# A change to a kernel

A Trainium2 kernel in raw Bass. Each change is traced through the code before it is run; then its result is given, and at the end why.

## The inputs

From the reference program:

~~~python
D_MODEL = 1024
BATCH = 1
SEQ = 512
DEPTH = 2
CHUNK = 64
N_MIXERS = 2
N_A = (DEPTH + 1) // 2
N_B = DEPTH // 2
N_HEADS_A = 16
HEAD_DIM_A = D_MODEL // N_HEADS_A
Q_BLOCK = 128
D_RNN = D_MODEL
N_BLOCKS_B = 8
BLOCK_B = D_RNN // N_BLOCKS_B
CONV_B = 4
LRU_C = 8.0
D_FF = 2816
CONV_F = 3
D_PLE = 256
LN_EPS = 1e-5
ALPHA = (2.0 * DEPTH) ** 0.25
BETA = (8.0 * DEPTH) ** -0.25
kernel_name = "fox_rglru_deepnorm_convffn_hybrid"
~~~

The reference program's inputs, by name, type and shape:

~~~text
x: float32 [1, 512, 1024]
p: float32 [2, 1, 512, 256]
a_w_in: float32 [1, 1024, 3088]
a_b_f: float32 [1, 16]
a_w_out: float32 [1, 1024, 1024]
b_w_in: float32 [1, 1024, 2048]
b_conv_w: float32 [1, 4, 1024]
b_conv_b: float32 [1, 1024]
b_w_a: float32 [1, 8, 128, 128]
b_b_a: float32 [1, 8, 128]
b_w_i: float32 [1, 8, 128, 128]
b_b_i: float32 [1, 8, 128]
b_lam: float32 [1, 1024]
b_w_out: float32 [1, 1024, 1024]
f_w_up: float32 [2, 1024, 5632]
f_conv_w: float32 [2, 3, 5632]
f_conv_b: float32 [2, 5632]
f_w_down: float32 [2, 2816, 1024]
ln1_g: float32 [2, 1024]
ln1_b: float32 [2, 1024]
ln2_g: float32 [2, 1024]
ln2_b: float32 [2, 1024]
ple_w: float32 [2, 256, 1024]
ple_gate_w: float32 [2, 1024, 1024]
ple_gate_b: float32 [2, 1024]
~~~

## The kernel

This version passes the check below. Parts that the changes do not touch are left out, as marked.

~~~python
from contextlib import ExitStack
import concourse.bass as bass
from concourse import mybir
F32 = mybir.dt.float32
F32R = mybir.dt.float32r
BF16 = mybir.dt.bfloat16
ALU = mybir.AluOpType
ACT = mybir.ActivationFunctionType
AX_X = mybir.AxisListType.X
P = 128
SEQ = 512
D_MODEL = 1024
DEPTH = 2
# ... lines 14 to 18 left out
CONV_B = 4
LN_EPS = 1e-5
ALPHA = (2.0 * DEPTH) ** 0.25
KT = D_MODEL // P
FT = D_FF // P
PAIRS = HEADS // 2
PLE_TILES = D_PLE // P
QT = SEQ // P
UNIT = KT * P
ROW = SEQ * 4
DOWN_LAST = 3
# ... lines 30 to 35 stand in the diff
SECOND_AT = (0, 1, 5, 6, 6)
BLOCK_BANK = (2, 3, 4, 7, 1, 2, 3, 4)
# ... lines 38 to 43 stand in the diff
MASKED = -3.0e38
LOG1P_TERMS = [1.0 / (2 * n + 1) for n in range(9)]
COLS = {}
def _columns():
    at = 0
    for layer in range(DEPTH):
# ... lines 50 to 57 left out
N_COLS = _columns()
class Phase:
    def __init__(self, slots, iters, first, filled, split_lead, used_lead, split_first, used_first):
        self.slots, self.iters, self.first, self.filled = slots, iters, first, filled
        self.split_lead, self.used_lead, self.split_first, self.used_first = (
            split_lead, used_lead, split_first, used_first)
    def unit(self, i, r):
        return i * len(self.slots) + (self.first + r)
# ... lines 66 to 77 left out
def plan():
    ring, apart = [3, 0, 1, 2], [7, 4, 5, 6]
    want = [("qkv", [0, 1, 2], PAIRS)]
    for layer in range(DEPTH):
# ... lines 82 to 86 left out
    phases, first, filled = {}, 0, [0] * SLOTS
    last_split, last_used = [-SLOTS] * SLOTS, [-SLOTS] * SLOTS
    for name, slots, iters in want:
        last_used[SLOTS:] = [first - 1] * SLOTS
        split_lead, used_lead, split_first, used_first = [], [], [], []
        before, at = list(filled), first
# ... lines 93 to 101 left out
        phases[name] = Phase(slots, iters, first, before, split_lead, used_lead, split_first, used_first)
        first = at
    return phases
def hybrid_trunk_kernel(nc, xT, pT, w_square, w_down, w_forget, b_forget, w_lru, columns, outT):
    phases = plan()
    with ExitStack() as ctx:
        def sem(name):
            return ctx.enter_context(nc.semaphore(name))
# ... lines 110 to 113 left out
        def place(name, shape, dt, where=None):
            n = 4 if dt != BF16 else 2
            for k in shape[1:]:
                n *= k
            n = (n + 63) // 64 * 64
            where = at if where is None else where
            t = nc.alloc_sbuf_tensor_at(name, shape, dt, offset=where[0])
            where[0] += n
            assert where[0] <= start + size, name
            return t
        ident = place("ident", [P, P], F32)
        ident_bf = place("ident_bf", [P, P], BF16)
        mask_bf = place("mask_bf", [P, P], BF16)
# ... lines 127 to 131 left out
        x_hi = place("x_hi", [P, KT, SEQ], F32R)
        mix_lo_at = at[0]
        x_lo = place("x_lo", [P, KT, SEQ], F32R)
# ... lines 135 to 150 left out
        cols = place("cols", [P, N_COLS], F32, small)
# ... lines 152 to 156 left out
        in_hi = place("in_hi", [P, KT, SEQ], F32R, a)
        in_lo = place("in_lo", [P, KT, SEQ], F32R, a)
        b = list(a)
        a = [shared]
        far_hi = place("far_hi", [P, SLOTS, UNIT], F32R, a)
        far_lo = place("far_lo", [P, SLOTS, UNIT], F32R, a)
# ... lines 163 to 170 left out
        probs_t = place("probs_t", [P, 2, tri], F32, a)
        z_chan = place("z_chan", [P, SEQ], F32, a)
        fg = place("fg", [P, 6, QT * HEADS], F32, a)
        up_to = place("up_to", [P, SEQ], F32, a)
        c_rows = place("c_rows", [HEADS, 2, SEQ], F32R, a)
# ... lines 176 to 181 stand in the diff
        a = list(b)
        w_ai = place("w_ai", [P, KT, 2 * P], F32, a)
        emb_at = a[0]
        conv_x = place("conv_x", [P, 4, SEQ], F32, a)
        decay = place("decay", [P, 2, SEQ], F32, a)
# ... lines 187 to 190 left out
        emb = place("emb", [P, KT, SEQ], F32, a)
        banks = [ctx.enter_context(nc.psum_tensor(f"bank{n}", [P, SEQ], F32)) for n in range(8)]
        rows_dram = nc.dram_tensor("norm_rows", (DEPTH, 32, P), F32, kind="Internal").ap()
        c_dram = nc.dram_tensor("forget_rows", (HEADS, 2, SEQ), F32, kind="Internal").ap()
        unit_loaded = [sem(f"unit_loaded{s}") for s in range(SLOTS)]
        unit_split = sem("unit_split")
        unit_used = sem("unit_used")
# ... lines 198 to 204 stand in the diff
            sem(n) for n in ("fg_done", "fg_chan", "fg_turned", "fg_abs", "fg_exp", "fg_steps", "fg_summed",
                             "fg_rows"))
        fg_stored, row_loaded = sem("fg_stored"), sem("row_loaded")
        q_read, q_ready, kv_read, k_ready = sem("q_read"), sem("q_ready"), sem("kv_read"), sem("k_ready")
        vt_done, vt_read = sem("vt_done"), sem("vt_read")
        s_done, max_ready, exp_ready, probs_ready = (sem("s_done"), sem("max_ready"), sem("exp_ready"),
                                                     sem("probs_ready"))
        pt_done, pt_read, pv_done = sem("pt_done"), sem("pt_read"), sem("pv_done")
        o_read = sem("o_read")
        tile_read = {n: sem(f"{n}_read") for n in phases if n not in ("qkv", "rgx", "rgg")}
        flat_done, flat_read, flat_stored, rows_loaded = (
            sem(n) for n in ("flat_done", "flat_read", "flat_stored", "rows_loaded"))
        block_turned, x_tok_ready = sem("block_turned"), sem("x_tok_ready")
        sum_done, var_ready, dev_ready, norm_ready, turn_done, ln_hi, ln_lo, x_back = (
            sem(n) for n in ("sum_done", "var_ready", "dev_ready", "norm_ready", "turn_done", "ln_hi", "ln_lo",
                             "x_back"))
        conv_first, conv_done, gelu_done, h_ready, h_hi_ready, h_lo_ready = (
            sem(n) for n in ("conv_first", "conv_done", "gelu_done", "h_ready", "h_hi_ready", "h_lo_ready"))
        p_loaded, p_hi_ready, p_lo_ready, gated, emb_added = (
            sem(n) for n in ("p_loaded", "p_hi_ready", "p_lo_ready", "gated", "emb_added"))
        lru_w_loaded = sem("lru_w_loaded")
        lam_exp, lam_abs = sem("lam_exp"), sem("lam_abs")
        rg_first, rg_conv, rg_gates, rg_sig, rg_input, rg_sqrt, rg_state, rg_gelu, rg_y = (
# ... lines 228 to 234 stand in the diff
        def ln_bank(n, t, half):
            return banks[t + (half if n % 2 == 0 else 1 - half) * QT]
        def four(bank):
# ... lines 238 to 243 stand in the diff
                with engine.Fori(1, ph.iters) as i:
                    yield i
        def one(t, m):
# ... lines 247 to 253 stand in the diff
                if n == 0:
                    sp.wait_ge(flat_stored, 16)
                else:
                    sp.wait_ge(norm_ready, n * 2 * QT)
                src = rows_dram[n // 2, (n % 2) * 16:(n % 2) * 16 + 16, :].rearrange("a n -> (a n)")
                sp.dma_start(rows[:].rearrange("p a n -> p (a n)"),
                             src.partition_broadcast(P)).then_inc(rows_loaded, 16)
            square_first = 0
            for name, ph in phases.items():
                base, n, layer = square_first, len(ph.slots), int(name[-1]) if name[-1] in "01" else 0
                for i in rounds(sp, ph):
                    for r, place_at in enumerate(ph.slots):
                        if name == "qkv" and isinstance(i, int) and r == 0:
                            continue
                        s = place_at % SLOTS
                        sp.wait_ge(unit_split, ph.stage_free(i, r))
                        to = stage[:, s, :]
                        if name.startswith("down") or name.startswith("out"):
# ... lines 272 to 275 left out
                            to = to.rearrange("p (a n) -> p a n", a=4)
# ... lines 277 to 280 left out
                        else:
                            src = w_square[bass.ds(i * n + (base + r), 1), :, :].rearrange("a p n -> (a p) n")
                        sp.dma_start(to, src).then_inc(unit_loaded[s], 16)
# ... lines 284 to 287 left out
                if name == "gate0":
                    norm_rows(2)
                    sp.wait_ge(unit_used, phases["down0"].done(0, FT - 1))
                    sp.dma_start(w_ai[:], w_lru.rearrange("m p n -> p m n")).then_inc(lru_w_loaded, 16)
                if name == "rgg":
# ... lines 293 to 302 stand in the diff
            pool.memset(waiter[:], 0.0)
            pool.memset(ident[:], 1.0)
            pool.memset(ident_bf[:], 1.0)
            pool.memset(mask_bf[:], 0.0)
            pool.memset(up_to[:], 1.0)
# ... lines 308 to 310 left out
            for m in (ident, ident_bf):
# ... lines 312 to 315 left out
            pool.affine_select(out=mask_bf[:], in_=mask_bf[:], compare_op=ALU.is_ge, fill=MASKED, base=0,
                               pattern=[[-1, P]], channel_multiplier=1)
            pool.drain()
            pool.sem_inc(consts_set, 1)
            for ph in phases.values():
                for i in rounds(pool, ph):
                    for r, place_at in enumerate(ph.slots):
                        s = place_at % SLOTS
                        high, low = (w_hi, w_lo) if place_at < SLOTS else (far_hi, far_lo)
                        pool.wait_ge(unit_loaded[s], ph.fills(i, r) * 16)
                        pool.wait_ge(unit_used, ph.slot_free(i, r))
                        if not isinstance(i, int):
                            pool.tensor_tensor(waiter[:], waiter[:], waiter[:], ALU.mult)
# ... lines 329 to 333 left out
                        for c in range(0, UNIT, UNIT // PIECES):
                            to = slice(c, c + UNIT // PIECES)
# ... lines 336 to 339 left out
        def _(pe):
            pe.sem_inc(unit_used, SLOTS)
            def unit_ready(ph, i, r):
                pe.wait_ge(unit_split, ph.done(i, r))
            def three(out, s, c, m_hi, m_lo, first, last):
                pe.matmul(out, w_hi[:, s, c:c + P], m_hi, start=first, stop=False)
                pe.matmul(out, w_hi[:, s, c:c + P], m_lo, start=False, stop=False)
                return pe.matmul(out, w_lo[:, s, c:c + P], m_hi, start=False, stop=last)
            def whole_tile(ph, i, r, bank, hi, lo, beside={}):
                unit_ready(ph, i, r)
                for k in range(KT):
                    if k - 1 in beside:
                        beside[k - 1]()
                    mm = three(banks[bank][:], ph.slots[r] % SLOTS, k * P, hi[:, k, :], lo[:, k, :], k == 0, k == KT - 1)
                mm.then_inc(unit_used, 1)
# ... lines 355 to 361 left out
            def turn_tile(n, t, half):
                pe.wait_ge(norm_ready, low_of(n, t, half))
                for a in range(4):
                    mm = pe.transpose(ln_bank(n, t, half)[:, a * P:(a + 1) * P],
                                      x[:, 4 * half + a, t * P:(t + 1) * P], ident[:])
                mm.then_inc(turn_done, 1)
# ... lines 368 to 371 left out
            def forget(k):
                g = k % 4 * QUAD
                mm = pe.matmul(banks[5][g:g + QUAD, :], wf[:, k, :], x[:, k, :], start=(k < 4), stop=(k >= 4),
                               skip_group_check=True)
# ... lines 376 to 384 left out
            def sum_forget():
                pe.wait_ge(fg_steps, 1)
                for t in range(QT):
                    mm = pe.matmul(banks[7][0:HEADS, t * P:SEQ], fg[:, 5, t * HEADS:(t + 1) * HEADS],
                                   up_to[:, 0:SEQ - t * P], start=(t == 0), stop=(t == QT - 1),
                                   skip_group_check=True)
                mm.then_inc(fg_summed, 1)
            qkv = phases["qkv"]
            S_AT = [(3, 384), (4, 0), (3, 0), (2, 0)]
            def project(j, r, bank, beside={}):
                whole_tile(qkv, j, r, bank, in_hi, in_lo, beside)
            def scores(j, h):
                pe.wait_ge(exp_ready, j * 8 + (h * 4 + 1))
                if h == 0:
                    pe.wait_ge(q_ready, j + 1)
                    pe.wait_ge(k_ready, j + 1)
                    pe.wait_ge(row_loaded, j * 16 + 16)
                for t in (3, 2, 0, 1):
                    bank, c = S_AT[t]
                    w = (t + 1) * P
                    if h == 0 and bank == VALUE_BANK:
                        pe.wait_ge(kv_read, j * 2 + 2)
                    pe.matmul(banks[bank][:, c:c + w], q_a[0:HEAD_DIM + 2, h, t * P:(t + 1) * P],
# ... lines 408 to 414 stand in the diff
            def turn_probs(j, h, step):
                if step == 0:
                    pe.wait_ge(probs_ready, j * 2 + (h + 1))
                pe.wait_ge(pt_read, j * 6 + (h * 3 + max(step, 1)))
                for kt in ((0,), (1,), (2, 3))[step]:
                    bank, c = PT_AT[kt]
                    for t in range(kt, QT):
                        a0 = (t * (t + 1) // 2 + kt) * P
                        mm = pe.transpose(banks[bank][:, c + (t - kt) * P:c + (t - kt + 1) * P],
                                          probs[:, h, a0:a0 + P], ident[:])
                mm.then_inc(pt_done, 1)
            def sum_values(j, tiles):
                if tiles[0] == 0:
                    pe.wait_ge(vt_read, j + 1)
                for kt in tiles:
                    w, c0 = (QT - kt) * P, sum(QT - t for t in range(kt)) * P
                    pe.wait_ge(pt_read, j * 6 + (3 + min(kt, 2) + 2))
                    for h in range(2):
                        mm = pe.matmul(banks[7][h * HEAD_DIM:(h + 1) * HEAD_DIM, kt * P:SEQ],
                                       v_tok[:, kt, h * HEAD_DIM:(h + 1) * HEAD_DIM], probs_t[:, h, c0:c0 + w],
                                       start=(kt == 0), stop=(kt == QT - 1), skip_group_check=True)
# ... lines 436 to 443 left out
            def head(j, h, at):
# ... lines 445 to 447 left out
                beside = {}
                for k, step in zip(at, steps):
                    beside.setdefault(k, []).append(step)
                return {k: (lambda todo=todo: [step() for step in todo]) for k, todo in beside.items()}
# ... lines 452 to 455 left out
            def turn_columns():
                pe.wait_ge(cols_loaded, 16)
                for layer in range(DEPTH):
                    c = COLS["ln1_g", layer]
                    mm = pe.transpose(banks[6][0:32, P + layer * P:2 * P + layer * P], cols[:, c:c + 32], ident[:])
# ... lines 461 to 466 stand in the diff
                pe.wait_ge(x_loaded[n], 16)
                forget(2 * n)
                forget(2 * n + 1)
                for m in {0: (0, 1), 1: (2, 3), 2: (), 3: (4,)}[n]:
                    first_block(m)
            pe.wait_ge(first_high, 1)
            for k in range(KT):
                pe.wait_ge(x_hi_ready, k + 1)
                first_pass(w_hi, in_hi, k, first=(k == 0))
            turn_forget()
            unit_ready(qkv, 0, 0)
            for k in range(KT):
                first_pass(w_lo, in_hi, k)
            first_block(5)
            first_block(6)
            for k in range(KT):
                pe.wait_ge(x_lo_ready, k + 1)
                mm = first_pass(w_hi, in_lo, k, last=(k == KT - 1))
            mm.then_inc(unit_used, 1)
# ... lines 486 to 501 left out
            def out_step(layer, half, t, k):
                ph = phases[f"out{layer}"]
# ... lines 504 to 522 left out
            def finish_early_out():
                early_out_last = 3
                for k in range(KT - 1):
                    mm = out_step(0, 0, early_out_last, k)
                    if k % 2 == 1:
                        mm.then_inc(unit_used, 1)
                pe.wait_ge(mix_lo_ready, KT)
                for t in range(QT):
                    mm = out_step(0, 0, t, KT - 1)
                    mm.then_inc(sum_done if t < QT - 1 else unit_used, 1)
            def first_half_out():
                for k in range(KT):
                    if k % 2 == 0:
                        unit_ready(phases["out1"], 0, k // 2)
# ... lines 537 to 541 left out
                    if k % 2 == 1:
                        mm.then_inc(unit_used, 1)
            def second_half_out(layer, n):
                beside = {(2, 0): (0, 0), (2, 1): (0, 1), (3, 1): (1, 0), (3, 2): (1, 1)}
                for t in range(QT):
                    for k in range(KT):
                        if (t, k) in beside:
                            turn_tile(n, *beside[t, k])
                        if t == 0 and k % 2 == 0:
                            unit_ready(phases[f"out{layer}"], 0, 4 + k // 2)
                        mm = out_step(layer, 1, t, k)
                        if t == QT - 1 and k % 2 == 1:
                            mm.then_inc(unit_used, 1)
                    if t < QT - 1:
                        mm.then_inc(sum_done, 1)
                turn_tile(n, 2, 0)
# ... lines 558 to 564 stand in the diff
                        unit_ready(ph, 0, r)
                        bank_free(r)
                    pe.matmul(at_banks[r][:, at], w_hi[:, s, c:c + P], x_hi[:, k, at], start=(k == 0), stop=False,
                              skip_group_check=early > 0)
                    pe.matmul(at_banks[r][:, at], w_lo[:, s, c:c + P], x_hi[:, k, at], start=False, stop=False,
                              skip_group_check=early > 0)
                def low_step(k, r, at=None):
                    c, s, at = k * P, ph.slots[r] % SLOTS, cols_of(r) if at is None else at
                    return pe.matmul(at_banks[r][:, at], w_hi[:, s, c:c + P], x_lo[:, k, at], start=False,
                                     stop=(k == KT - 1), skip_group_check=early > 0)
                def finished(mm):
                    mm.then_inc(unit_used, 1)
# ... lines 577 to 587 stand in the diff
                        high_step(k, r)
                    if k in late_turns:
                        late_turns[k]()
                pe.wait_ge(ln_lo, low_of(n, QT - 1, 0))
                for k in range(4):
                    for r in range(3):
                        low_step(k, r)
                pe.wait_ge(ln_hi, low_of(n, QT - 1, 1))
                pe.wait_ge(ln_lo, low_of(n, QT - 1, 1))
                for r in range(3):
                    for k in range(4, KT):
                        high_step(k, r)
                        mm = low_step(k, r)
                    finished(mm)
                for k in range(KT):
                    high_step(k, 3)
                    mm = low_step(k, 3)
                finished(mm)
            def up_phase(layer):
                name, n = f"up{layer}", 2 * layer
                ph = phases[name]
                square_phase(name, n, banks[0:4], {0: lambda: turn_tile(n, 2, 1), 1: lambda: turn_tile(n, 3, 1)},
                             lambda r: pe.wait_ge(ln_lo, low_of(n, r, 0)), EARLY)
                with pe.Fori(1, ph.iters) as i:
                    for r in range(4):
                        pe.wait_ge(tile_read[name], i * 4 + (r - 3))
                        whole_tile(ph, i, r, r, x_hi, x_lo)
            def down_step(layer, half, t, k):
                ph = phases[f"down{layer}"]
# ... lines 617 to 619 left out
            def down_phase(layer, n):
                ph = phases[f"down{layer}"]
                together = FT - 2 * DOWN_LAST
                for half in range(2):
                    for k in range(FT if half == 0 else together):
# ... lines 625 to 632 left out
                        if k % 2 == 1:
                            mm.then_inc(unit_used, 1)
                beside = {(2, 2): (0, 0), (2, 4): (0, 1)}
                for t in range(QT):
                    for k in range(together, FT):
# ... lines 638 to 642 left out
                        if t == QT - 1 and k % 2 == 1:
                            mm.then_inc(unit_used, 1)
                    if t < QT - 1:
                        mm.then_inc(sum_done, 1)
            def ple_tile(layer, m):
                ph = phases[f"ple{layer}"]
# ... lines 649 to 651 left out
                if m < 4:
                    t, half = m // 2, m % 2
                    pe.wait_ge(x_back, low_of(layer, t, half))
                else:
                    pe.wait_ge(tile_read[f"ple{layer}"], m - 3)
                pe.wait_ge(p_lo_ready, (layer + 1) * 2)
                for k in range(PLE_TILES):
                    mm = three(banks[GATE_BANK[m % 4]][:], ph.slots[r] % SLOTS, (c * 2 + k) * P, p_hi[:, k, :],
                               p_lo[:, k, :], k == 0, k == 1)
                mm.then_inc(emb_done if c < 3 else unit_used, 1)
            def embed_and_turn(layer, n):
                ple_tile(layer, 0)
                turn_tile(n, 1, 0)
                turn_tile(n, 1, 1)
                for m in (1, 2, 3):
                    ple_tile(layer, m)
                turn_tile(n, 2, 0)
                turn_tile(n, 2, 1)
                for m in (4, 5, 6):
                    ple_tile(layer, m)
                turn_tile(n, 3, 0)
                ple_tile(layer, 7)
                turn_tile(n, 3, 1)
            def gate_phase(layer, n):
                name = f"gate{layer}"
                square_phase(name, n, [banks[b] for b in GATE_BANK], {},
                             lambda r: pe.wait_ge(tile_read[f"ple{layer}"], 5 + r))
                for r in range(4, 8):
                    pe.wait_ge(tile_read[name], r - 3)
# ... lines 681 to 687 stand in the diff
                    pe.wait_ge(x_back, low_of(0, QT - 1, 1))
                if m >= 4:
                    pe.wait_ge(x_tok_ready, KT + m - 3)
                turn_block(m, NEXT_BANK[m % 4])
            def rest_of_layer(layer):
# ... lines 693 to 702 left out
            def rg_gate_products(m):
# ... lines 704 to 707 left out
                bank = 2 + 2 * (m % 2)
                pe.matmul(banks[bank][:], w_ai[:, m, 0:P], conv_x[:, m % 4, :], start=True, stop=True)
# ... lines 710 to 713 left out
            pe.wait_ge(tile_read["gate0"], KT - 2)
            pe.wait_ge(x_lo_ready, KT + 1)
            rg_tile("rgx", 0, 0, {k: (lambda k=k: pe.wait_ge(x_lo_ready, KT + k + 2)) for k in range(KT - 1)})
            pe.wait_ge(tile_read["gate0"], KT)
# ... lines 718 to 738 left out
        def _(dve):
# ... lines 740 to 755 left out
            def summed(n, layer, half, t):
                ph = phases[f"out{layer}" if n % 2 == 0 else f"down{layer}"]
                if t < QT - 1:
                    dve.wait_ge(sum_done, (n * 2 + half) * (QT - 1) + t + 1)
                else:
                    dve.wait_ge(unit_used, ph.done(0, (half + 1) * len(ph.slots) // 2 - 1))
                bank = ln_bank(n, t, half)
# ... lines 763 to 766 left out
            def centred(n, t, half):
                bank = ln_bank(n, t, half)
# ... lines 769 to 771 left out
            def normed(n, t, half):
                bias = rows[:, 1, half * SEQ:(half + 1) * SEQ].rearrange("p (a n) -> p a n", a=4)
                dve.scalar_tensor_tensor(block_of(x, t, half), four(ln_bank(n, t, half)), norm_stat[:, t, 15:16],
                                         bias, ALU.mult, ALU.add).then_inc(norm_ready, 1)
            def norm_low(n, t, half):
                dve.wait_ge(ln_hi, low_of(n, t, half))
                dve.tensor_tensor(block_of(x_lo, t, half), four(ln_bank(n, t, half)),
                                  block_of(x_hi, t, half).bitcast(F32), ALU.subtract).then_inc(ln_lo, 1)
            def layer_norm(n, layer):
# ... lines 781 to 785 left out
                for t in range(QT):
# ... lines 787 to 800 left out
                        centred(n, 2, 1)
                        normed(n, 2, 1)
                    if t == QT - 1:
                        norm_low(n, t - 1, 0)
                    centred(n, t, 1)
# ... lines 806 to 811 stand in the diff
            dve.sem_inc(fg_padded, 1)
            dve.wait_ge(fg_w_loaded, 16)
            dve.tensor_copy(wf[:, :, 0:HEADS], wf_in[:]).then_inc(fg_padded, 1)
            for m in range(KT):
                dve.wait_ge(x_hi_ready, m + 1)
                dve.tensor_tensor(in_lo[:, m, :], x[:, m, :], in_hi[:, m, :].bitcast(F32),
                                  ALU.subtract).then_inc(x_lo_ready, 1)
                if m == 5:
                    dve.wait_ge(fg_b_loaded, 16)
                    dve.wait_ge(fg_done, 1)
                    dve.tensor_scalar(z_chan[:], banks[5][:], bf[:, 0:1], None, ALU.add).then_inc(fg_chan, 1)
# ... lines 823 to 826 left out
            dve.scalar_tensor_tensor(e, z, -1.0, z, ALU.mult, ALU.max).then_inc(fg_abs, 1)
# ... lines 828 to 830 left out
            dve.tensor_scalar(z, z, -1.0, 0.0, ALU.mult, ALU.max)
            dve.drain()
            dve.scalar_tensor_tensor(minus_log, acc, 2.0, z, ALU.mult, ALU.add).then_inc(fg_steps, 1)
# ... lines 834 to 838 left out
            dve.tensor_tensor(le, lz, cols[:, c:c + KT], ALU.max).then_inc(lam_abs, 1)
            def queries(j, scored):
                dve.wait_ge(unit_used, phases["qkv"].done(j, 0))
# ... lines 842 to 852 left out
                dve.sem_inc(q_read, 1)
                dve.tensor_copy(q_b[HEAD_DIM:P, :, :], q_a[0:HEAD_DIM, :, :])
                dve.drain()
                dve.sem_inc(q_ready, 1)
            def keys_low(j):
# ... lines 858 to 862 left out
                dve.sem_inc(k_ready, 1)
# ... lines 864 to 869 left out
            def normalise(j, h):
# ... lines 871 to 878 left out
                dve.sem_inc(probs_ready, 1)
            def mixed(j):
# ... lines 881 to 885 left out
                dve.sem_inc(mix_lo_ready, 1)
                dve.sem_inc(o_read, 1)
            dve.sem_inc(o_read, 1)
# ... lines 889 to 892 left out
            dve.tensor_tensor(c_rows[:, 1, :], banks[7][0:HEADS, :], c_rows[:, 0, :].bitcast(F32),
                              ALU.subtract).then_inc(fg_rows, 1)
# ... lines 895 to 901 left out
            dve.tensor_scalar(lz, lam4[:, 5, :], -2.0, None, ALU.mult).then_inc(lam_abs, 1)
# ... lines 903 to 916 left out
            def conv_ffn(layer):
                name = f"up{layer}"
                base = COLS["conv", layer]
                with dve.Fori(0, FT // 2) as i:
                    for half in range(2):
                        for part in (1, 0):
# ... lines 923 to 925 left out
                            dve.wait_ge(conv_first, layer * 2 * FT + i * 4 + (half * 2 + (2 - part)))
                            dve.scalar_tensor_tensor(t[:, 1:SEQ], banks[r][:, 0:SEQ - 1], cols[:, bass.ds(c + 1, 1)],
                                                     t[:, 1:SEQ], ALU.mult, ALU.add)
                            dve.drain()
                            dve.scalar_tensor_tensor(t[:, 2:SEQ], banks[r][:, 0:SEQ - 2], cols[:, bass.ds(c, 1)],
                                                     t[:, 2:SEQ], ALU.mult, ALU.add).then_inc(conv_done, 1)
                            dve.wait_ge(conv_done, layer * 2 * FT + i * 4 + (half * 2 + (2 - part)))
                        dve.sem_inc(tile_read[name], 2)
                        n = layer * FT + i * 2 + (half + 1)
                        dve.wait_ge(gelu_done, n)
                        dve.tensor_tensor(tmp[:, half * 2, :], tmp[:, half * 2, :], tmp[:, half * 2 + 1, :],
                                          ALU.mult).then_inc(h_ready, 1)
                        dve.wait_ge(h_hi_ready, n)
                        lo = h_lo[:, bass.ds(i * 2 + half, 1), :].rearrange("p a n -> p (a n)")
                        hi = h_hi[:, bass.ds(i * 2 + half, 1), :].rearrange("p a n -> p (a n)")
                        dve.tensor_tensor(lo, tmp[:, half * 2, :], hi.bitcast(F32), ALU.subtract)\
                            .then_inc(h_lo_ready, 1)
            def embed(layer):
                for k in range(PLE_TILES):
                    dve.wait_ge(p_hi_ready, layer * 2 + k + 1)
# ... lines 946 to 970 stand in the diff
                embed(layer)
                layer_norm(2 * layer + 1, layer)
                gate(layer)
            dve.sem_inc(h_lo_ready, 2)
            rest_of_layer(0)
            def rg_convolve(m):
                c = m * (CONV_B + 1) + COLS["rg_conv"]
                dve.wait_ge(rg_first, m + 1)
                for lag in range(1, CONV_B):
                    dve.scalar_tensor_tensor(conv_x[:, m % 4, lag:SEQ], banks[m % 2][:, 0:SEQ - lag],
                                             cols[:, c + CONV_B - 1 - lag:c + CONV_B - lag],
                                             conv_x[:, m % 4, lag:SEQ], ALU.mult, ALU.add)
                    dve.drain()
                dve.sem_inc(rg_conv, 1)
            def rg_gated_input(m):
                dve.wait_ge(rg_sig, m + 1)
                dve.tensor_tensor(drive[:, m % 2, :], banks[3 + 2 * (m % 2)][:], conv_x[:, m % 4, :],
                                  ALU.mult).then_inc(rg_input, 1)
            def rg_scan(m):
                dve.wait_ge(rg_sqrt, m + 1)
                half_t = banks[6 + m % 2][:]
                dve.scalar_tensor_tensor(half_t, decay[:, m % 2, :], 1.0, half_t, ALU.add, ALU.mult)
                dve.drain()
                dve.tensor_tensor(half_t, half_t, drive[:, m % 2, :], ALU.mult)
                dve.drain()
                dve.tensor_tensor_scan(state[:, m, :], decay[:, m % 2, :], half_t, 0.0, ALU.mult,
                                       ALU.add).then_inc(rg_state, 1)
            def rg_output(m):
                dve.wait_ge(rg_gelu, m + 1)
                dve.wait_ge(rg_state, m + 1)
                dve.tensor_tensor(banks[m][:], state[:, m, :], banks[m][:], ALU.mult).then_inc(rg_y, 1)
            def rg_low(m):
                dve.wait_ge(mix_hi_ready, m + 1 + KT)
                dve.tensor_tensor(mix_lo[:, m, :], banks[m][:], mix_hi[:, m, :].bitcast(F32),
                                  ALU.subtract).then_inc(mix_lo_ready, 1)
            for m in range(4):
                rg_convolve(m)
            rg_gated_input(0)
# ... lines 1009 to 1017 stand in the diff
            rg_scan(3)
            rg_gated_input(4)
# ... lines 1020 to 1027 stand in the diff
            for m in range(KT + 1):
                if m < KT:
                    rg_output(m)
                if m > 0:
                    rg_low(m - 1)
            rest_of_layer(1)
        @block.scalar
        def _(act):
            def deviation(n, t):
                act.wait_ge(var_ready, n * QT + t + 1)
                act.activation(norm_stat[:, t, 14:15], norm_stat[:, t, 13:14], ACT.Sqrt,
                               bias=LN_EPS).then_inc(dev_ready, 1)
            def norm_high(n, t, half):
                act.wait_ge(turn_done, low_of(n, t, half))
                act.copy(block_of(x_hi, t, half), four(ln_bank(n, t, half))).then_inc(ln_hi, 1)
            def channel_rows(n, layer, t, half):
                act.wait_ge(ln_lo, low_of(n, t, half))
                act.copy(block_of(x, t, half), four(ln_bank(n, t, half))).then_inc(x_back, 1)
            def token_block(m, bank):
                act.wait_ge(block_turned, m + 1)
# ... lines 1048 to 1054 stand in the diff
            act.wait_ge(consts_set, 1)
            for g in range(0, P, QUAD):
                picked = act.copy(pick[g:g + QUAD, :], ident[g:g + QUAD, g:g + HEADS])
            picked.then_inc(pick_set, 1)
            for m in range(KT):
                if m % 2 == 0:
                    act.wait_ge(x_loaded[m // 2], 16)
                act.copy(in_hi[:, m, :], x[:, m, :]).then_inc(x_hi_ready, 1)
            def first_block_rows(m):
                act.wait_ge(block_turned, m + 1)
                act.wait_ge(x_lo_ready, m + 1)
# ... lines 1066 to 1072 left out
            def key_tiles(j):
                for to in (k_a, k_b):
# ... lines 1075 to 1077 left out
                act.sem_inc(kv_read, 1)
            act.wait_ge(unit_used, phases["qkv"].done(0, 1))
            key_tiles(0)
            act.wait_ge(flat_done, 1)
            act.copy(flat[:].rearrange("p a n -> p (a n)"), banks[6][0:32, P:P + DEPTH * P]).then_inc(flat_read, 1)
# ... lines 1083 to 1092 left out
            def keys(j):
                act.wait_ge(unit_used, phases["qkv"].done(j, 1))
# ... lines 1095 to 1097 left out
            def values(j, turned):
                act.wait_ge(unit_used, phases["qkv"].done(j, 2))
# ... lines 1100 to 1105 left out
            def exponentials(j, h, weighed):
                if weighed:
                    act.wait_ge(pt_done, j * 6 - (3 - h * 3))
                for n, (t, (bank, c)) in enumerate(((3, (2, 0)), (2, (3, 0)), (0, (3, 384)), (1, (4, 0)))):
                    act.wait_ge(max_ready, j * 8 + (h * 4 + max(n + 1, 3 if n in (1, 2) else 0)))
                    a0, w = t * (t + 1) // 2 * P, (t + 1) * P
                    act.activation(probs[:, h, a0:a0 + w], banks[bank][:, c:c + w], ACT.Exp,
                                   bias=stat[:, h, t:t + 1], accum_out=stat[:, h, 4 + t:5 + t])
                    act.drain()
                    act.sem_inc(exp_ready, 1)
            def turned_probs(j, h, weighed):
                for step, (bank, a0, w) in enumerate(((5, 0, 512), (6, 512, 384), (5, 896, 384))):
# ... lines 1118 to 1120 left out
                    act.copy(probs_t[:, h, a0:a0 + w], banks[bank][:, 0:w]).then_inc(pt_read, 1)
# ... lines 1122 to 1136 left out
            act.sem_inc(pt_read, 1)
            act.sem_inc(exp_ready, 1)
# ... lines 1139 to 1146 left out
            def conv_ffn(layer):
                name = f"up{layer}"
                base = COLS["conv", layer]
                with act.Fori(0, FT // 2) as i:
                    for half in range(2):
                        act.wait_ge(unit_used, phases[name].done(i, half * 2 + 1))
                        act.wait_ge(h_lo_ready, i * 2 + (layer * FT + half + 1))
                        for part in (1, 0):
                            r = half * 2 + part
                            c = (i * 4 + r) * (CONV_F + 1) + base
                            act.activation(tmp[:, r, :], banks[r][:], ACT.Identity, bias=cols[:, bass.ds(c + 3, 1)],
                                           scale=cols[:, bass.ds(c + 2, 1)]).then_inc(conv_first, 1)
# ... lines 1159 to 1162 left out
                        act.copy(h_hi[:, bass.ds(i * 2 + half, 1), :].rearrange("p a n -> p (a n)"),
                                 tmp[:, half * 2, :]).then_inc(h_hi_ready, 1)
            def embedding_input(layer):
                act.wait_ge(unit_used, phases[f"up{layer}"].done(2 * FT // 4 - 1, 3))
# ... lines 1167 to 1171 left out
            def embedding(layer, m):
                if m % 4 < 3:
                    act.wait_ge(emb_done, layer * 6 + m // 4 * 3 + m % 4 + 1)
                else:
                    act.wait_ge(unit_used, phases[f"ple{layer}"].done(0, m // 4))
                act.copy(emb[:, m, :], banks[GATE_BANK[m % 4]][:]).then_inc(tile_read[f"ple{layer}"], 1)
            def gate(layer):
                name = f"gate{layer}"
# ... lines 1180 to 1185 stand in the diff
                        act.wait_ge(emb_added, m + 1)
                        act.copy(in_hi[:, m, :], gate_bank).then_inc(x_hi_ready, 1)
                        act.wait_ge(x_lo_ready, KT + m + 1)
                        act.copy(x[:, m, :], gate_bank).then_inc(tile_read[name], 1)
                        if m in (5, 6):
# ... lines 1191 to 1236 left out
            def rg_conv_first(m):
                c = m * (CONV_B + 1) + COLS["rg_conv"]
                act.wait_ge(unit_used, phases["rgx"].done(0, m))
                if m >= 4:
                    act.wait_ge(rg_input, m - 3)
                act.activation(conv_x[:, m % 4, :], banks[m % 2][:], ACT.Identity,
                               bias=cols[:, c + CONV_B:c + CONV_B + 1],
                               scale=cols[:, c + CONV_B - 1:c + CONV_B]).then_inc(rg_first, 1)
            def rg_sigmoids(m):
# ... lines 1246 to 1249 left out
                act.activation(banks[3 + 2 * (m % 2)][:], banks[3 + 2 * (m % 2)][:], ACT.Sigmoid,
                               bias=cols[:, d:d + 1])
                act.drain()
                act.sem_inc(rg_sig, 1)
# ... lines 1254 to 1263 left out
            def rg_gelu_of(m):
                act.wait_ge(unit_used, phases["rgg"].done(0, m))
# ... lines 1266 to 1312 left out
    for layer in range(DEPTH):
# ... lines 1314 to 1335 left out
    out = nc.dram_tensor("outT", (KT, P, SEQ), F32, kind="ExternalOutput").ap()
# ... lines 1337 to 1339 left out
~~~

## The check

Each version is built for the chip and then run in the instruction-level simulator with its race detector on. The run must end, and the outputs must be finite and agree with the reference within bounds. A version can fail by a data race, a semaphore race, a deadlock, NaN or inf, wrong values, a read of memory that it has not written, or a refusal by the build. The simulator fills memory that was never written with NaN and refuses most reads of bytes that still belong to an earlier tile.

## Change 1, to the kernel above

~~~diff
--- before.py
+++ after.py
@@ -30,6 +30,7 @@
 SLOTS = 4
 QUAD = 32
 PIECES = 4
+WARM_UP = 11
 TURN_AT = 2
 FIRST_AT = (1, 1, 5)
 VALUE_BANK = 4
@@ -38,6 +39,7 @@
 GATES_AT = (1, 4)
 GATE_BANK = (4, 0, 5, 1)
 NEXT_BANK = (2, 3, 6, 7)
+LAST_BANK = (5, 2)
 TILE_ORDER = [[(0, 0), (0, 1), (1, 0), (1, 1), (2, 0), (3, 0), (2, 1), (3, 1)],
               [(t, half) for t in range(4) for half in range(2)]]
 EARLY = 2 * P
@@ -176,6 +178,7 @@
         wf = place("wf", [P, KT, QUAD], F32, a)
         bf = place("bf", [P, 1], F32, a)
         wf_in = place("wf_in", [P, KT, HEADS], F32, a)
+        warm = place("warm", [P, SEQ], BF16, a)
         pick = place("pick", [P, HEADS], F32, a)
         stat = place("stat", [P, 2, 12], F32, a)
         flat = place("flat", [32, DEPTH, P], F32, a)
@@ -198,7 +201,7 @@
         x_loaded = [sem(f"x_loaded{n}") for n in range(KT // 2)]
         fg_w_loaded, fg_b_loaded, cols_loaded = sem("fg_w_loaded"), sem("fg_b_loaded"), sem("cols_loaded")
         fg_padded, pick_set, first_high = sem("fg_padded"), sem("pick_set"), sem("first_high")
-        consts_set = sem("consts_set")
+        consts_set, warm_set = sem("consts_set"), sem("warm_set")
         x_hi_ready, x_lo_ready = sem("x_hi_ready"), sem("x_lo_ready")
         mix_hi_ready, mix_lo_ready = sem("mix_hi_ready"), sem("mix_lo_ready")
         fg_done, fg_chan, fg_turned, fg_abs, fg_exp, fg_steps, fg_summed, fg_rows = (
@@ -228,7 +231,7 @@
             sem(n) for n in ("rg_first", "rg_conv", "rg_gates", "rg_sig", "rg_input", "rg_sqrt", "rg_state",
                              "rg_gelu", "rg_y"))
         emb_done = sem("emb_done")
-        stored = sem("stored")
+        last_part, stored = sem("last_part"), sem("stored")
         block = ctx.enter_context(nc.Block())
         def low_of(n, t, half):
             return n * 2 * QT + TILE_ORDER[n % 2].index((t, half)) + 1
@@ -238,6 +241,8 @@
             return bank[:].rearrange("p (a n) -> p a n", a=4)
         def block_of(tile, t, half):
             return tile[:, 4 * half:4 * half + 4, t * P:(t + 1) * P]
+        def part_of(part):
+            return slice(part * SEQ // 2, (part + 1) * SEQ // 2)
         def rounds(engine, ph):
             yield 0
             if ph.iters > 1:
@@ -247,7 +252,7 @@
             return t[:, m, :] if isinstance(m, int) else t[:, bass.ds(m, 1), :].rearrange("p a n -> p (a n)")
         @block.sync
         def _(sp):
-            for n in (0, 1, 3):
+            for n in range(3):
                 sp.dma_start(x[:, 2 * n:2 * n + 2, :], xT[:, 2 * n:2 * n + 2, :]).then_inc(x_loaded[n], 16)
             sp.wait_ge(x_loaded[3], 16)
             def norm_rows(n):
@@ -293,10 +298,14 @@
                     square_first += 2 * n
                 elif name != "rgx" and not name.startswith("down"):
                     square_first += ph.iters * n
-            for m in range(KT):
+            for m in range(KT - 1):
                 sp.wait_ge(emb_added, KT + m + 1)
                 sp.dma_start(outT[m], x[:, m, :]).then_inc(stored, 16)
-            sp.wait_ge(stored, 16 * KT)
+            for part in range(2):
+                sp.wait_ge(emb_added, 2 * KT + part)
+                to = part_of(part)
+                sp.dma_start(outT[KT - 1][:, to], x[:, KT - 1, to]).then_inc(stored, 16)
+            sp.wait_ge(stored, 16 * (KT + 1))
         @block.gpsimd
         def _(pool):
             pool.sem_inc(unit_split, SLOTS)
@@ -408,7 +417,9 @@
                               k_a[0:HEAD_DIM + 2, h, 0:w], start=True, stop=False, skip_group_check=True)
                     pe.matmul(banks[bank][:, c:c + w], q_b[:, h, t * P:(t + 1) * P], k_b[:, h, 0:w],
                               start=False, stop=False, skip_group_check=True)
-                    mm = pe.matmul(banks[bank][:, c + w - P:c + w], ident_bf[:], mask_bf[:], start=False,
+                for t in (3, 2, 0, 1):
+                    bank, c = S_AT[t]
+                    mm = pe.matmul(banks[bank][:, c + t * P:c + (t + 1) * P], ident_bf[:], mask_bf[:], start=False,
                                    stop=True, skip_group_check=True)
                 mm.then_inc(s_done, 1)
             PT_AT = [(5, 0), (6, 0), (5, 0), (5, 256)]
@@ -461,6 +472,9 @@
                 mm.then_inc(flat_done, 1)
             def first_pass(w, rows, k, first=False, last=False):
                 return pe.matmul(banks[0][:], w[:, 0, k * P:(k + 1) * P], rows[:, k, :], start=first, stop=last)
+            pe.wait_ge(warm_set, 1)
+            for n in range(WARM_UP):
+                pe.matmul(banks[7][:], warm[:, 0:P], warm[:], start=True, stop=True)
             pe.wait_ge(fg_padded, 2)
             pe.wait_ge(consts_set, 1)
             for n in range(KT // 2):
@@ -558,7 +572,7 @@
             def square_phase(name, n, at_banks, late_turns, bank_free, early=0):
                 ph = phases[name]
                 def cols_of(r):
-                    return slice(early if r == 0 else 0, SEQ)
+                    return slice(early if r < 2 else 0, SEQ)
                 def high_step(k, r, at=None):
                     c, s, at = k * P, ph.slots[r] % SLOTS, cols_of(r) if at is None else at
                     if k == 0:
@@ -577,11 +591,12 @@
                 if early:
                     first = slice(0, early)
                     pe.wait_ge(ln_lo, low_of(n, 1, 1))
-                    for k in range(KT):
-                        if k == 5:
-                            turn_tile(n, 3, 0)
-                        high_step(k, 0, first)
-                        low_step(k, 0, first)
+                    for r in range(2):
+                        for k in range(KT):
+                            if (r, k) == (1, 3):
+                                turn_tile(n, 3, 0)
+                            high_step(k, r, first)
+                            low_step(k, r, first)
                 pe.wait_ge(ln_hi, low_of(n, QT - 1, 0))
                 for k in range(4):
                     for r in range(3):
@@ -681,7 +696,19 @@
                     beside = {}
                     if layer == 0 and r >= 6:
                         beside = {k: (lambda m=m: next_block(m)) for k, m in zip((1, 3), (2 * r - 12, 2 * r - 11))}
-                    whole_tile(phases[name], 0, r, GATE_BANK[r % 4], x_hi, x_lo, beside)
+                    if layer == DEPTH - 1 and r == 7:
+                        last_tile(phases[name], r)
+                    else:
+                        whole_tile(phases[name], 0, r, GATE_BANK[r % 4], x_hi, x_lo, beside)
+            def last_tile(ph, r):
+                unit_ready(ph, 0, r)
+                pe.wait_ge(x_back, low_of(1, QT - 1, 1))
+                for part, bank in enumerate(LAST_BANK):
+                    to = part_of(part)
+                    for k in range(KT):
+                        mm = three(banks[bank][:, to], ph.slots[r] % SLOTS, k * P, x_hi[:, k, to], x_lo[:, k, to],
+                                   k == 0, k == KT - 1)
+                    mm.then_inc(unit_used if part else last_part, 1)
             def next_block(m):
                 pe.wait_ge(tile_read["gate0"], m + 1)
                 if m == 0:
@@ -806,6 +833,7 @@
                     normed(n, t, 1)
                 for t, half in TILE_ORDER[n % 2][5:]:
                     norm_low(n, t, half)
+            dve.memset(warm[:], 0.0).then_inc(warm_set, 1)
             dve.memset(wf[:, :, HEADS:QUAD], 0.0)
             dve.memset(bf[:], 0.0)
             dve.drain()
@@ -946,25 +974,31 @@
                     dve.tensor_tensor(p_lo[:, k, :], p_in[:, k, :], p_hi[:, k, :].bitcast(F32),
                                       ALU.subtract).then_inc(p_lo_ready, 1)
             def gate(layer):
-                name = f"gate{layer}"
-                last = layer == DEPTH - 1
+                if layer == DEPTH - 1:
+                    for m in range(KT - 1):
+                        gated_out(m, GATE_BANK[m % 4], slice(0, SEQ), KT + m + 1)
+                    for part, bank in enumerate(LAST_BANK):
+                        gated_out(KT - 1, bank, part_of(part), 2 * KT + part)
+                    return
                 with dve.Fori(0, 2) as i:
                     for r in range(4):
                         m = i * 4 + r
-                        xm = x[:, bass.ds(m, 1), :].rearrange("p a n -> p (a n)")
                         gate_bank = banks[GATE_BANK[r]][:]
-                        dve.wait_ge(gated, i * 4 + (layer * KT + r + 1))
-                        dve.tensor_tensor(gate_bank, gate_bank,
-                                          emb[:, bass.ds(m, 1), :].rearrange("p a n -> p (a n)"), ALU.mult)
+                        dve.wait_ge(gated, i * 4 + (r + 1))
+                        dve.tensor_tensor(gate_bank, gate_bank, one(emb, m), ALU.mult)
                         dve.drain()
-                        dve.tensor_tensor(xm if last else gate_bank, gate_bank, xm, ALU.add).then_inc(emb_added, 1)
-                        if not last:
-                            dve.wait_ge(x_hi_ready, i * 4 + (KT + r + 1))
-                            dve.tensor_tensor(one(in_lo, m), gate_bank, one(in_hi, m).bitcast(F32),
-                                              ALU.subtract).then_inc(x_lo_ready, 1)
+                        dve.tensor_tensor(gate_bank, gate_bank, one(x, m), ALU.add).then_inc(emb_added, 1)
+                        dve.wait_ge(x_hi_ready, i * 4 + (KT + r + 1))
+                        dve.tensor_tensor(one(in_lo, m), gate_bank, one(in_hi, m).bitcast(F32),
+                                          ALU.subtract).then_inc(x_lo_ready, 1)
                         dve.drain()
-                        if last:
-                            dve.sem_inc(tile_read[name], 1)
+            def gated_out(m, bank, to, count):
+                dve.wait_ge(gated, count)
+                dve.tensor_tensor(banks[bank][:, to], banks[bank][:, to], emb[:, m, to], ALU.mult)
+                dve.drain()
+                dve.tensor_tensor(x[:, m, to], banks[bank][:, to], x[:, m, to], ALU.add).then_inc(emb_added, 1)
+                dve.drain()
+                dve.sem_inc(tile_read["gate1"], 1)
             def rest_of_layer(layer):
                 layer_norm(2 * layer, layer)
                 conv_ffn(layer)
@@ -1009,9 +1043,9 @@
             rg_gated_input(1)
             rg_convolve(4)
             rg_scan(0)
-            rg_scan(1)
             rg_convolve(5)
             rg_gated_input(2)
+            rg_scan(1)
             rg_gated_input(3)
             rg_convolve(6)
             rg_scan(2)
@@ -1020,8 +1054,8 @@
             rg_gated_input(5)
             rg_convolve(7)
             rg_scan(4)
+            rg_gated_input(6)
             rg_scan(5)
-            rg_gated_input(6)
             rg_gated_input(7)
             rg_scan(6)
             rg_scan(7)
@@ -1048,7 +1082,7 @@
                 act.copy(x[:, m % KT, :], banks[bank][:]).then_inc(x_tok_ready, 1)
             act.dma_start(wf_in[:], w_forget).then_inc(fg_w_loaded, 16)
             act.dma_start(stage[:, 0, :], w_square[0]).then_inc(unit_loaded[0], 16)
-            act.dma_start(x[:, 4:6, :], xT[:, 4:6, :]).then_inc(x_loaded[2], 16)
+            act.dma_start(x[:, 6:8, :], xT[:, 6:8, :]).then_inc(x_loaded[3], 16)
             act.wait_ge(fg_padded, 1)
             act.dma_start(bf[0:HEADS, :], b_forget).then_inc(fg_b_loaded, 16)
             act.dma_start(cols[:], columns).then_inc(cols_loaded, 16)
@@ -1180,6 +1214,11 @@
                 for m in range(KT):
                     gate_bank = banks[GATE_BANK[m % 4]][:]
                     c = COLS["gate_b", layer] + m
+                    if layer == DEPTH - 1 and m == KT - 1:
+                        act.wait_ge(last_part, 1)
+                        gate_bank = banks[LAST_BANK[0]][:, part_of(0)]
+                        act.activation(gate_bank, gate_bank, ACT.Sigmoid, bias=cols[:, c:c + 1]).then_inc(gated, 1)
+                        gate_bank = banks[LAST_BANK[1]][:, part_of(1)]
                     act.wait_ge(unit_used, phases[name].done(0, m))
                     act.activation(gate_bank, gate_bank, ACT.Sigmoid, bias=cols[:, c:c + 1]).then_inc(gated, 1)
                     if layer < DEPTH - 1:
~~~

### Trace

1. Inventory, in the diff's order.
 - `WARM_UP = 11` and `LAST_BANK = (5, 2)`: new constants, the second naming PSUM banks.
 - `warm` [P, 512] BF16: 1024 bytes more per partition before `pick`, `stat`, `flat`.
 - Semaphores `warm_set` and `last_part`; helper `part_of` (0:256, 256:512).
 - sync: x loads 0, 1, 2; `x_loaded[3]` now comes from scalar's queue.
 - Final stores: seven whole tiles, then two halves of tile 7.
 - `scores`: the mask matmuls move to a second loop over t, banks 2, 3, 4.
 - PE warm-up matmuls into bank 7.
 - `square_phase`: early columns for r = 0 and 1, banks 0 and 1; `turn_tile(n, 3, 0)` moves.
 - `gate_phase`: `last_tile` for layer 1, r = 7, banks 5 and 2.
 - dve: memset of `warm`; `gate` split by layer; `gated_out`.
 - dve: `rg_scan(1)` and `rg_gated_input(6)` change place.
 - act: x[6:8] load; a split sigmoid for the last tile.

2. Warm-up. `dve.memset(warm[:], 0.0).then_inc(warm_set, 1)` writes all 512 columns, and PE waits `warm_set` 1 before reading. Operands are bf16, the moving one 128 by 512, one bank of output, which is legal. Could bank 7 be in use by another engine? PE is at its start, and the later printed writers of bank 7 (`first_block(3)` through `BLOCK_BANK`, `sum_forget`) are PE instructions behind it. PE matmuls complete in program order, so this closes. The space total cannot be formed from the printed lines, and the growth is 1 KiB.

3. Loads. Sync issues n = 0, 1, 2, then waits `x_loaded[3]` 16. Act issues the [6:8] load before its first wait, `act.wait_ge(fg_padded, 1)`. All four semaphores get one DMA each, so each 16 is a full landing. There is no cycle.

4. Final stores. Layer 0 gives `emb_added` 8 increments. Layer 1 gives 9 to 15 for m = 0..6, then 16 and 17 for the halves. Sync waits KT+m+1 = 9..15, then 2*KT+part = 16, 17. Nine DMAs give 144, and `16 * (KT + 1)` = 144. Closed.

5. `scores`. Before, each t ran start, accumulate, mask. Mask columns: c+w-P equals c+t*P, so the address is unchanged. Does the new order disturb the written bits? The first loop runs t = 3 (bank 2, 0:512), 2 (bank 3, 0:384), 0 (bank 3, 384:512), 1 (bank 4, 0:256). The line with `start=True` is issued for every t. By the Trainium skill's PSUM page, a start matmul clears the bits of the whole 2 KiB bank in the quadrants it writes. So t = 0 clears the bits of bank 3 columns 0:384, where t = 2 holds finished sums.
 The second loop then issues t = 2's mask into bank 3, 256:384, with `start=False`. The bits are clear there, so it overwrites. The diagonal block of rows 256 to 383 becomes plain 0 or -3e38 in place of score plus mask, for each head. The old order masked t = 2 before t = 0's start, so it was not hit. This is a finite wrong-value fault, with no ordering fault: PE writes in order and `s_done` follows the last mask.

6. `square_phase` early part. For r = 1: high and low steps for k = 0..7 on columns 0:256 of bank 1 finish before the later start on 256:512, so clearing bank 1's bits does no harm. The `ln_lo` wait for (1, 1) covers t = 0, 1 tiles of both halves, which are columns 0:256 of `x_hi` and `x_lo`. `turn_tile(n, 3, 0)` with n even writes bank 3, not 0 or 1. Closed. The gate calls use early = 0, where `slice(0, SEQ)` results for each r.

7. `last_tile`, counters. Part 0 increments `last_part` and part 1 increments `unit_used`, so the unit is counted once. Act waits `last_part` 1, sigmoids bank 5 columns 0:256, then waits `unit_used` and sigmoids bank 2 columns 256:512. `gated` reaches 16 and 17, which `gated_out` awaits as 2*KT+part. Closed.

8. `last_tile`, banks. Are banks 5 and 2 free? From layer norm n = 3, bank 5 held (t=1, half 0) and bank 2 held (t=2, half 1). `pe.wait_ge(x_back, low_of(1, QT - 1, 1))` is 8 + 7 + 1 = 16, so all channel copies are done. That closes the norm's use.
 What of the gate tiles? `GATE_BANK = (4, 0, 5, 1)`, so r = 4, 5, 6 use banks 4, 0, 5. Tile 6 is in bank 5. For r = 7 PE waits `pe.wait_ge(tile_read[name], r - 3)`, value 4, meaning tiles 0..3 are read. That was right for bank 1, held by tile 3. It says nothing of tile 6.

9. Follow bank 5. PE finishes `whole_tile(..., r = 6, bank 5)` and increments `unit_used`. Act for m = 6 waits that and sigmoids `banks[5]` in place over 0:512. Dve, in `gated_out(6, 5, slice(0, SEQ), 15)`, reads and writes bank 5 twice, and increments `tile_read["gate1"]` to 7. PE meanwhile goes to `last_tile`: `unit_ready` for unit 7 (`unit_split`), `x_back` 16, then a start matmul to bank 5, 0:256.
 Could the pool's `unit_split` carry the order? Its printed waits are `unit_loaded` and `unit_used`, neither of which counts act's or dve's work on tile 6. Sync's stage wait is on `unit_split` too. No path runs from tile 6's readers to PE's write. PE write against act and dve on one bank and the same columns is unordered. The PSUM page says such a meeting raises a collision, with reads returning wrong data.

10. Bank 2 beside this: no gate tile uses it, and part 1 follows the `x_back` wait. Closed.

11. `rg` moves. `rg_gated_input(2)` writes `drive[:, 0]` after `rg_scan(0)`; `rg_gated_input(3)` writes `drive[:, 1]` after `rg_scan(1)`; `rg_gated_input(6)` writes `drive[:, 0]` after `rg_scan(4)`. The buffers are safe. Act's waits in `rg_sigmoids` are left out, so whether they fit cannot be read here.

12. Weighing. Two faults hold on every schedule. The mask overwrite in step 5 comes earlier in the run but only shows when outputs are compared. The bank 5 conflict in steps 8 and 9 is unordered by any semaphore, so the race detector should report it while the kernel runs, before a comparison. The forecast is a data race on bank 5 between PE's first half of tile 7 and act or dve on tile 6, with wrong values behind it.

Verdict before the run: it fails with a data race (chance of passing: 2 in 100).

### Result

The version failed with a data race.

~~~text
PsumBankConflict: PSUM bank conflict (core 0): Activation READ(bank5) and the earlier PE WRITE(bank5) both use PSUM bank 5, partitions 0-31, and nothing orders them: the earlier instruction is PE instruction #5755 and engine Activation is only synchronized with PE instructions through #5749.
Prior Instruction I-5341 :  PE Matmult out=[dt.float32@bank5_set:[[512, 128], [1, 256]]] in=[dt.float32r@x_hi_55_set+512:[[4096, 128], [1, 256]], dt.float32r@w_lo_62_set+2176:[[4096, 128], [1, 128]]] start_tensor_calc=False stop_tensor_calc=False tile_size=(128, 128) tile_position=(0, 0) 
Current Instruction I-7523 : ACT Activation wait:S[unit_used]>=211 out=[dt.float32@bank5_set:[[512, 128], [1, 512]]] in=[dt.float32@bank5_set:[[512, 128], [1, 512]], dt.float32@cols_68_set+254:[[496, 128], [1, 1]], 1, 0] func=ActivationFunctionType.Sigmoid  update:S[gated]++1
~~~

## Trying a fix

Steps 8 and 9: PE #5755 is the 256-column first half of tile 7. Activation's 512-column sigmoid of tile 6 on bank5, after unit_used 211, is synchronized only through #5749. The repair needs a released bank; tile_read 4 covers bank 1. Step 5's mask overwrite also needs mending.

~~~diff
--- before.py
+++ after.py
@@ -40,5 +40,5 @@
 GATE_BANK = (4, 0, 5, 1)
 NEXT_BANK = (2, 3, 6, 7)
-LAST_BANK = (5, 2)
+LAST_BANK = (1, 2)
 TILE_ORDER = [[(0, 0), (0, 1), (1, 0), (1, 1), (2, 0), (3, 0), (2, 1), (3, 1)],
               [(t, half) for t in range(4) for half in range(2)]]
@@ -415,5 +415,5 @@
                         pe.wait_ge(kv_read, j * 2 + 2)
                     pe.matmul(banks[bank][:, c:c + w], q_a[0:HEAD_DIM + 2, h, t * P:(t + 1) * P],
-                              k_a[0:HEAD_DIM + 2, h, 0:w], start=True, stop=False, skip_group_check=True)
+                              k_a[0:HEAD_DIM + 2, h, 0:w], start=(t != 0), stop=False, skip_group_check=True)
                     pe.matmul(banks[bank][:, c:c + w], q_b[:, h, t * P:(t + 1) * P], k_b[:, h, 0:w],
                               start=False, stop=False, skip_group_check=True)
~~~

Bank 1 held tile 3, whose readers finish before tile_read 4; tile 6 keeps bank 5 alone. In scores, t = 2's start clears all of bank 3, so t = 0 without a start overwrites 384:512 and leaves the bits of 0:384 set. Both masks then add. No count or space changes. The message reached gate1, so earlier ordering likely holds; the remaining risk is a value fault or a conflict in the last stores. Chance of passing: 90 in 100.

The patched version passed the check.

The run confirms that the two edits together pass; neither was tested alone, and nothing ran on a chip. They cure both faults. Bank 1 needs no new wait, and the grouped masks and the split last tile stay, so no part of the change is given up. The other place to mend is `last_tile`: keeping bank 5 with a wait for `tile_read["gate1"]` to reach 7 would add order between tiles 6 and 7.

## Why change 1 failed

The deciding rule comes from the message and the Trainium skill's PSUM page: two engines on one bank and quadrant must be ordered. Before the change, tile 7 used bank 1, last held by tile 3, and the wait for 4 protected it. A chip could be harmed. The new `start=True` matmul can overwrite tile 6 before its sigmoid, or the accesses can collide. This was not run there.

The trace in hindsight. Steps 8 and 9 decided it: the wait for 4 frees tile 3's bank, not tile 6's.

Two details are false, and neither changes the forecast. Step 9 says that dve reads and writes bank 5 twice: `gated_out` reads it twice but writes it once, since its second instruction writes `x`. Step 2 gives the later printed writers of bank 7 as PE instructions: `rg_scan` on dve also writes `banks[6 + m % 2]`, much later in the run.

Step 5 named a second fault, which the first run did not reach as a comparison because the race came first. The patched version mends it with `start=(t != 0)`. The start of t = 2 clears the bits of all of bank 3, so t = 0 overwrites 384:512 without a start of its own, and the bits of 0:384 stay set for the late mask. The mask fault rests on the PSUM page's rule and not on a run.

Step 11 left act's waits in `rg_sigmoids` open, and step 2 formed no space total. The patched version passes with both as the change left them.

To carry over. When a tile's output moves to another PSUM bank, recount which earlier tile last held that bank and whether the existing wait value covers its readers. When masks move behind several starts, check that no start between a sum and its mask clears that sum's bits: a start clears the whole bank in the quadrants it writes.
